# A change to a kernel

A Trainium2 kernel in raw Bass. Each change is traced through the code before it is run; then its result is given, and at the end why.

## The inputs

From the reference program:

~~~python
D_MODEL = 1024
BATCH = 1
SEQ = 128
DEPTH = 1
DEC_BATCH = 1
DEC_SEQ = 512
PAST_LEN = 128
GRID_W = 64
HEAD_DIM = 64
N_Q_HEADS = 8
N_KV_HEADS = 2
GQA_GROUP = N_Q_HEADS // N_KV_HEADS
D_ATTN = N_Q_HEADS * HEAD_DIM
D_KV = N_KV_HEADS * HEAD_DIM
RWKV_HEAD = 64
N_RWKV_HEADS = 8
D_RWKV = N_RWKV_HEADS * RWKV_HEAD
DECAY_LORA = 32
AAA_LORA = 32
GATE_LORA = 96
D_RWKV_IN = 3 * D_RWKV + 2 * DECAY_LORA + 2 * AAA_LORA + GATE_LORA
D_IN = D_ATTN + 2 * D_KV + D_RWKV_IN
D_MIX = D_ATTN + D_RWKV
RWKV_SPLITS = [D_RWKV, 2 * D_RWKV, 3 * D_RWKV, 3 * D_RWKV + 2 * DECAY_LORA, 3 * D_RWKV + 2 * DECAY_LORA + 2 * AAA_LORA]
N_GROUPS = 4
EXPERTS_PER_GROUP = 4
N_EXPERTS = N_GROUPS * EXPERTS_PER_GROUP
TOP_K_FINE = 2
D_EXPERT = 512
Q_BLOCK = 128
ROPE_THETA = 10000.0
NORM_EPS = 1e-6
GN_EPS = 64e-5
DECAY_SCALE = 0.6065306597
kernel_name = 'hymba_gqa_rwkv7_hmoe_diffusion_step'
~~~

The reference program's inputs, by name, type and shape:

~~~text
x_prompt: float32 [1, 128, 1024]
x_sample: float32 [1, 512, 1024]
cache_k: float32 [1, 1, 128, 2, 64]
cache_v: float32 [1, 1, 128, 2, 64]
state_rwkv: float32 [1, 1, 2, 8, 64, 64]
c: float32 [1, 1024]
c_ctx: float32 [1024]
w_mod: float32 [1, 1024, 6144]
b_mod: float32 [1, 6144]
norm1_g: float32 [1, 1024]
norm2_g: float32 [1, 1024]
w_in: float32 [1, 1024, 2528]
mu_shift: float32 [1, 2, 1760]
q_norm_g: float32 [1, 64]
k_norm_g: float32 [1, 64]
w0: float32 [1, 2, 512]
w_lora_up: float32 [1, 2, 32, 512]
a0: float32 [1, 2, 512]
a_lora_up: float32 [1, 2, 32, 512]
g_lora_up: float32 [1, 96, 512]
k_k: float32 [1, 512]
k_a: float32 [1, 512]
r_k: float32 [1, 8, 64]
ln_x_g: float32 [1, 512]
ln_x_b: float32 [1, 512]
w_out: float32 [1, 1024, 1024]
router_c: float32 [1, 1024, 4]
router_c_b: float32 [1, 4]
router_f: float32 [1, 1024, 16]
router_f_b: float32 [1, 16]
exp_gate: float32 [1, 16, 1024, 512]
exp_up: float32 [1, 16, 1024, 512]
exp_down: float32 [1, 16, 512, 1024]
~~~

## The kernel

This version passes the check below. Parts that the changes do not touch are left out, as marked.

~~~python
from contextlib import ExitStack
import numpy as np
import concourse.bass as bass
from concourse import mybir
F32 = mybir.dt.float32
I32 = mybir.dt.int32
ACT = mybir.ActivationFunctionType
ALU = mybir.AluOpType
AX = mybir.AxisListType
P = 128
D = 1024
KT = D // P
# ... lines 13 to 21 left out
D_RWKV = 512
# ... lines 23 to 29 left out
NG, EPG, NE = 4, 4, 16
FE = 512
QROWS = 32
CAPQ = (4, 3, 5, 2, 2, 4, 2, 2, 4, 3, 3, 3, 3, 4, 2, 2)
FIXED = (1, 0)
STORED = sum(CAPQ) // 4 - 1
# ... lines 36 to 64 left out
    half, pos = q // C, q % C
# ... lines 66 to 120 left out
def build(nc, x_prompt, x_sample, cache_k, cache_v, state_rwkv, c, c_ctx, w_mod, b_mod, norm1_g, norm2_g, w_in,
# ... lines 122 to 125 left out
    with ctx:
# ... lines 127 to 133 left out
        ps = ctx.enter_context(nc.psum_tensor("ps", [P, 8, 512], F32))
        def view(at, *shape):
            n = int(np.prod(shape))
            assert at + n <= 53000, (at, n)
            v = arena[:, at:at + n]
            if len(shape) == 1:
                return v
            names = "abcdef"[:len(shape)]
            return v.rearrange("p (%s) -> p %s" % (" ".join(names), " ".join(names)), **dict(zip(names, shape)))
# ... lines 143 to 166 left out
        LORA_AT = top[0]
# ... lines 168 to 186 left out
        CB = top[0]
# ... lines 188 to 193 left out
        xg_d = nc.dram_tensor("gathered_tokens", (SPARE_ROW + P, D), F32, kind="Internal").ap()
        yg_d = nc.dram_tensor("expert_outputs", (NR * P, D), F32, kind="Internal").ap()
        mod_d = nc.dram_tensor("mod_scratch", (2, 4 * D), F32, kind="Internal").ap()
        MIX_SUMS_END = R + 4 * T + T + PAST + 8 * NC4 * T + 2 * NTT * D_RWKV + 24 * P + T + 120
        at = R
        xs = view(at, NTT, D); at += NTT * D
        w_low = view(at, KT, LORA_IN + GATE_LORA)
        small_at = at + 3300; at += 4 * D
# ... lines 202 to 206 left out
        htmp = view(at, 2, D); at += 2 * D
# ... lines 208 to 243 left out
        def landed(what):
            return 16 * turn_in_slot[what]
# ... lines 246 to 270 left out
        ksq = view(R + NTT * D + 640, NC4, T)
# ... lines 272 to 276 left out
        qn = view(R + NTT * D, NTT, 640)
        sq = qn
        hss, hrs = view(R + NTT * D + 3200, NTT, 10), view(R + NTT * D + 3250, NTT, 10)
# ... lines 280 to 420 left out
        with nc.Block() as block:
            @block.sync
            def _(sp):
# ... lines 424 to 426 left out
                for n, (what, slot) in enumerate(order1):
                    src, w = chunk_of(what)
                    if held_by[what]:
# ... lines 430 to 432 left out
                        elif kind == "qkv":
                            sp.wait_ge(qkv_mm, 2 * NTT)
                        elif kind == "rw":
# ... lines 436 to 442 left out
                    for e in ZERO_BEHIND.get(n, ()):
# ... lines 444 to 482 left out
            def _(act):
# ... lines 484 to 486 left out
                act.dma_start(brows[0:2 * KT, :], b_mod[0, 0:2 * D].rearrange("(k p) -> k p", p=P)).then_inc(ld_bg, 16)
# ... lines 488 to 589 left out
            def _(dve):
                ch = Chain(dve, dve1)
                dve.memset(rstd, 1.0).then_inc(ones_set, 1)
                def scaled(tt):
                    one = slice(tt, tt + 1)
                    dve.wait_ge(act1, tt + 1)
                    dve.tensor_scalar(ssq[:, one], ssq[:, one], 1.0 / D, EPS, ALU.mult, ALU.add).then_inc(var_ok, 1)
# ... lines 597 to 752 left out
            def _(pe):
                def four_columns(bank, what, row=0, first=True, last=True):
                    pe.wait_ge(ld_ring[slot_of(what)], landed(what))
# ... lines 756 to 773 left out
                def q_project(tt, half):
# ... lines 775 to 778 left out
                    if tt == 0:
                        pe.wait_ge(ld_ring[slot_of(("qkv", half))], landed(("qkv", half)))
# ... lines 781 to 818 left out
                pe.wait_ge(ld_ring[slot_of(("rw", 3))], landed(("rw", 3)))
# ... lines 820 to 855 left out
                def beside_last(k):
# ... lines 857 to 860 left out
                    for tt in VALUES_BESIDE.get(k, ()):
# ... lines 862 to 884 left out
                for n, e in list(enumerate(E_ORDER))[N_LOW:]:
                    what = ("rw", e // 4)
                    if n in (2, 6, 10):
                        pe.wait_ge(ld_ring[slot_of(what)], landed(what))
# ... lines 889 to 903 left out
                    for J in MOD2_AT.get(n, ()):
                        mod2(J)
            @block.sync
            def _(sp):
# ... lines 908 to 911 left out
                sp.dma_start(yg_d[STORED * P:, :].rearrange("p (h n) -> p h n", n=512),
# ... lines 913 to 1154 left out
            def _(dve):
# ... lines 1156 to 1167 left out
                def product(n, k):
# ... lines 1169 to 1175 left out
                    elif k == 1:
                        dve.tensor_tensor(K__, K__, by_chunk(rws[:, 4 + c4, :]), ALU.mult).then_inc(bk_ok, 1)
                    elif k == 2:
# ... lines 1179 to 1188 left out
                    elif k == 3:
                        dve.tensor_tensor(B__, B__, ei, ALU.mult)
                    elif k == 4:
# ... lines 1192 to 1320 left out
        shift2, gate1, gain2 = (view(CHM + n * CHUNK, 2, D) for n in (8, NCH, NCH + 2))
# ... lines 1322 to 1338 left out
        with nc.Block() as block:
            @block.sync
            def _(sp):
                assert steps_until(1, 0, 2) <= 2 and steps_until(0, 0, 4) <= 4
                assert steps_until(1, 7, NCH) <= 6 and steps_until(1, 4, 7) <= 8
                for s in range(2, STEPS):
# ... lines 1345 to 1348 left out
                    for k, done in enumerate((d1_mm, l5_mm, d2_mm)):
# ... lines 1350 to 1356 left out
                        elif s in (4, 5):
# ... lines 1358 to 1393 left out
            def _(pe):
# ... lines 1395 to 1435 left out
                def right_sides(s):
                    S, u = state_in(s), UV[s % 2]
                    for z in range(2):
# ... lines 1439 to 1441 left out
                        elif s:
# ... lines 1443 to 1683 left out
                                dve.tensor_tensor(by_head(S1), by_head(S1), pc_, ALU.mult).then_inc(s_ok[z], 1)
                            else:
                                dve.tensor_tensor(by_head(S1), by_head(sn), pc_, ALU.mult).then_inc(s_ok[z], 1)
                    for z in range(2):
                        if visited(z, s):
                            q = token_half(z, s)
                            ya = rows(ytok, q)[:, chunk_at(z, s) // 2]
                            dve.wait_ge(y_mm, s + 1)
                            dve.wait_ge(y_ok[1 - z], last_step(1 - z, chunk_at(z, s)) + 1)
                            dve.tensor_tensor(ya, ya, rows(ps, q)[:, BY, :].rearrange("q (h n) -> q h n", n=C), ALU.add).then_inc(y_ok[z], 1)
        HALF = NC4 * T
        rwT, yn = view(CB, NC4, T), view(CB + HALF, NCH, NC4, C)
        catT = [attnX, rwT]
        WOUT = CHM
        h2 = [view(P + D, D), view(P, D), view(CB + HALF + 2 * D, D), view(CB + HALF + D, D), view(CB + HALF, D)]
        XS = 53000 - NTT * D
        xs2 = view(XS, NTT, D)
        gate2 = view(XS - 2 * D, 2, D)
        RING, PIECE = XS - 2 * D - 9 * KT * FE, KT * FE
        h2T = view(CB + HALF + 3 * D, 2, 4, P)
        def h2T_of(tt, k4):
            return h2T[:, tt % 2] if k4 else rwT[:, :, tt * P:(tt + 1) * P]
        assert YACC + NCH * NC4 * C <= XS - 2 * D and RING >= CB + HALF
        wg = [view(RING + j * PIECE, KT, FE) for j in (1, 8, 5)]
        wu = [view(RING + j * PIECE, KT, FE) for j in (2, 3, 6)]
# ... lines 1709 to 1714 stand in the diff
            w = exp_gate[0, e] if isinstance(e, int) else exp_gate[0][bass.ds(e, 1)].squeeze(0)
            return w.rearrange("(p k) n -> p k n", p=P)
        def up_of(e):
            w = exp_up[0, e] if isinstance(e, int) else exp_up[0][bass.ds(e, 1)].squeeze(0)
            return w.rearrange("(p k) n -> p k n", p=P)
        def down_of(e):
            w = exp_down[0, e] if isinstance(e, int) else exp_down[0][bass.ds(e, 1)].squeeze(0)
# ... lines 1722 to 1727 stand in the diff
            return eng.value_load(plan_i[0:1, NE + n:NE + n + 1], min_val=0, max_val=(NE - 1) * T)
        xg = [view(P, D), view(CB + D, D)]
        SEGS = [[(0, 0, 0, 2), (1, 2, 0, 2)], [(0, 0, 2, CAPQ[0] - 2), (1, CAPQ[0] - 2, 2, CAPQ[1] - 2)]] + [[] for _ in range(NR - 2)]
        for n in range(len(FIXED), NE):
            at, to = sum(CAPQ[:n]), sum(CAPQ[:n + 1])
            for r in range(at // 4, (to - 1) // 4 + 1):
                lo, hi = max(at, 4 * r), min(to, 4 * r + 4)
                SEGS[r].append((n, lo - 4 * r, lo - at, hi - lo))
        assert all(sum(nq for _, _, _, nq in one) == 4 for one in SEGS)
        FIRST_ROUND = [min(r for r in range(NR) if n in [i for i, _, _, _ in SEGS[r]]) for n in range(NE)]
        LAST_ROUND = [max(r for r in range(NR) if n in [i for i, _, _, _ in SEGS[r]]) for n in range(NE)]
        def load_rows(eng, r):
            for n, c0, q0, nq in SEGS[r]:
                if n < len(FIXED):
                    src = xg_d[FIXED[n] * T + QROWS * q0:FIXED[n] * T + QROWS * (q0 + nq), :]
                else:
                    src = xg_d[bass.ds(row_at(eng, n) + QROWS * q0, QROWS * nq), :]
                eng.dma_start(xg[r % 2][QROWS * c0:QROWS * (c0 + nq)], src).then_inc(ld_first, 16)
        def rows_landed(r):
            return 16 * sum(len(one) for one in SEGS[:r + 1]) if r < 2 else 16 * (r // 2)
        lv = [LORA_AT]
        def small_view(*shape):
            v = view(lv[0], *shape)
            lv[0] += int(np.prod(shape))
            assert lv[0] <= LORA_AT + 4 * D_RWKV
# ... lines 1753 to 1771 left out
        part_logits = view(P + 2 * D, 2, P)
        assert P + 2 * D + 2 * P <= _CONST["ones"][0]
# ... lines 1774 to 1784 left out
        scattered.append(sem("scattered_2"))
        parts_ok = act5
        ld_cols, rw_ok, base_mm, x2a_ok, h2c_ok = sem("ld_mod_columns"), sem("route_w_ok"), sem("base_mm"), sem("x2_half_ok"), sem("turned_half_ok")
        attn_read, row_ok = sem("attn_read"), sem("row_numbers_ok")
        BATCHES = ((0, 3), (3, 4), (4, NTT))
        RANK_PLACE = ((0, 64), (1, 128), (5, 0))
        def logit_bank(tt):
            return (0, 0, 1, 1, 5)[tt]
        def part_at(tt):
            return 2 * P + (tt % 2) * P
        yo, hid, xgT, sg, hidT = view(CB, D), view(CB + 2 * D, FE), view(P + D, KT, P), view(P + 2 * D, FE), view(LORA_AT + 4 * D_RWKV, 4, P)
        assert CB + 2 * D + FE <= RING and P + 2 * D + FE <= _CONST["prio"][0] and lv[0] <= LORA_AT + 4 * D_RWKV
        (xgT_mm, xgT_ok, g6_mm, u6_mm, sg_ok, hsg_ok, hid_ok, hT6_mm, hT6_ok, y6_mm, yo_ok) = (sem(n) for n in (
            "xgT_mm", "xgT_ok", "gate_mm", "up_mm", "sig6_ok", "gsig_ok", "hid_ok", "hidT_mm", "hidT_ok", "down_mm",
            "yo_ok"))
        over_ok = sem("over_ok")
        (o_rows, o_gate, o_up, o_down, o_xt, o_xo, o_gm, o_um, o_sg, o_hs, o_hid, o_ht, o_ho, o_ym, o_ya, o_yv) = (sem(n) for n in (
            "o_rows", "o_gate_w", "o_up_w", "o_down_w", "o_turned", "o_turn_ok", "o_gate_mm", "o_up_mm", "o_sig", "o_gsig", "o_hid",
            "o_hid_mm", "o_hidT", "o_down_mm", "o_y_act", "o_y_dve"))
        GA, UP, XT0, HT, Y0 = 0, 1, 2, 4, 5
        OSLOT = 2
        assert LAST_ROUND[NE - 3] == STORED - 1 and NE % 3 == 1 and STORED % 2 and FIRST_ROUND[NE - 2] == STORED
        iota = view(LORA_AT - P, P)
        early_ok, ld_iota, m7_ok, oh_mm, oh_ok, f_mm, y7, st7 = (sem(n) for n in (
            "early_rows_ok", "ld_iota", "weights_by_row", "weights_turned", "weights_by_slot", "final_mm", "y7", "st7"))
# ... lines 1810 to 1817 stand in the diff
        def y_rows(r):
            return xg[1] if r == STORED - 1 else y_last if r == STORED else yo
        def hid_turned(r):
            return hidT_next if r == STORED - 1 else hidT
        by_row = [sq.rearrange("p a b -> p (a b)")[:, 0:P], sq.rearrange("p a b -> p (a b)")[:, P:],
                  sq2.rearrange("p a b -> p (a b)")[:, 0:P], sq2.rearrange("p a b -> p (a b)")[:, P:]]
        one_choice = view(CB + 2 * D + FE, P)
        slot_a, slot_b = view(LORA_AT + 5 * D_RWKV, P), xg[0][:, 0:512].rearrange("p (c t) -> p c t", t=P)
        assert CB + 2 * D + FE + P <= RING and KT * (NG + NE) + NG + NE + 2 * NTT + 2 * NC4 * NCH >= 2 * P
        rel = small_view(2, 2, NTT)
        ORDER7 = [(tt, half) for half in range(2) for tt in (1, 2, 3, 0, 4)]
        BANKS7 = (0, 1, 2, 3, 4, 7)
        BATCH_IN, BATCHES7 = {9: 0, 10: 1}, ((0, 1, 2, 3), (4,))
        def by_slot(tt):
            return slot_b[:, tt] if tt < 4 else slot_a
        def down_bank(r):
            return XT0 if r == STORED - 1 else Y0
        o_by_slot, o_by_row = flat0[:, 0:NTT * P].rearrange("p (t s) -> p t s", s=P), flat0[:, D:D + NTT * P].rearrange("p (t s) -> p t s", s=P)
        o_scaled = flat0[:, 2 * D:3 * D]
        def halves7(v):
            return v.rearrange("p (h n) -> p h n", h=2)
        def tiles_of(r):
            if len(SEGS[r]) == 1:
                return [(0, P, SEGS[r][0][0])]
            w = 64 if all(nq == 2 for _, _, _, nq in SEGS[r]) else 32
# ... lines 1843 to 1845 left out
        with nc.Block() as block:
            @block.sync
            def _(sp):
# ... lines 1849 to 1852 left out
                for a, i in enumerate((2, 1)):
                    for cc in range(2):
                        sp.dma_start(mod_cols[:, a, cc, :], mod_d[cc, D * i:D * (i + 1)].rearrange("(k p) -> p k", p=P),
                                     allow_slow_non_contiguous=True).then_inc(ld_cols, 16)
                for i, dst, done in ((2, gain2, ld_m2), (1, shift2, ld_m2), (3, gate2, ld_g2b)):
                    for cc in range(2):
                        sp.dma_start(dst[:, cc, :], mod_d[cc, D * i:D * (i + 1)].partition_broadcast(P)).then_inc(done, 16)
                sp.dma_start(wu[0], exp_up[0, FIXED[0]].rearrange("(p k) n -> p k n", p=P)).then_inc(ld_u[0], 16)
                sp.wait_ge(cat_ok, NTT)
                for n in range(2):
                    sp.dma_start(wg[n], gate_of(FIXED[n])).then_inc(ld_g[n], 16)
                sp.wait_ge(scattered[0], 96)
                sp.wait_ge(scattered[1], 32)
                load_rows(sp, 0)
                sp.wait_ge(mix_mm, 2 * NTT)
                sp.dma_start(wu[1], up_of(FIXED[1])).then_inc(ld_u[1], 16)
                sp.wait_ge(attn_read, 1)
                sp.dma_start(wd[0], down_of(FIXED[0])).then_inc(ld_d[0], 16)
                sp.wait_ge(h2_ok, NTT)
                sp.wait_ge(table_ok, 1)
                sp.wait_ge(scattered[2], 32)
                load_rows(sp, 1)
                e = expert_at(sp, 2)
                sp.dma_start(wg[2], gate_of(e)).then_inc(ld_g[2], 16)
                sp.dma_start(wu[2], up_of(e)).then_inc(ld_u[2], 16)
                sp.dma_start(wd[1], down_of(FIXED[1])).then_inc(ld_d[1], 16)
                sp.dma_start(wd[2], down_of(e)).then_inc(ld_d[2], 16)
                sp.dma_start(iota, consts[:, NCONST + 8 * C:]).then_inc(ld_iota, 16)
                order = sorted((3 * FIRST_ROUND[n] + (0, 1, 5)[k], n, k) for n in range(3, NE) for k in range(3))
                for _, n, k in order:
                    r = LAST_ROUND[n - 3]
                    e = expert_at(sp, n)
                    if k == 0:
                        sp.wait_ge(g6_mm, r + 1)
                        sp.dma_start(wg[n % 3], gate_of(e)).then_inc(ld_g[n % 3], 16)
                    elif k == 1:
# ... lines 1889 to 1896 stand in the diff
                for n, (tt, half) in enumerate(ORDER7):
                    sp.wait_ge(y7, n + 1)
                    store(tt, half)
                sp.wait_ge(over_ok, 1)
                more = n_over(sp)
                with sp.If(more > 0):
                    sp.wait_ge(y6_mm, NR + 1)
                    sp.wait_ge(st7, 32 * NTT)
                    with sp.Fori(0, NOV) as j:
                        with sp.If(j < more):
                            e = sp.value_load(over_i[0:1, bass.ds(j + 1, 1)], min_val=0, max_val=NE - 1)
                            sp.wait_ge(o_gm, j + 1)
                            sp.dma_start(wg[OSLOT], gate_of(e)).then_inc(o_gate, 16)
# ... lines 1910 to 1916 stand in the diff
                    sp.wait_ge(st7, 64 * NTT)
                sp.wait_ge(st7, 32 * NTT)
            @block.gpsimd
            def _(pool):
                for b, (t0, t1) in enumerate(BATCHES):
                    pool.wait_ge(slot_ok, b + 1)
                    for tt in range(t0, t1):
                        for r in range(2):
                            pool.indirect_dma_start(
                                out=xg_d, out_offset=bass.IndirectOffsetOnAxis(ap=slot_i[:, r * NTT + tt:r * NTT + tt + 1], axis=0),
                                in_=h2[tt], in_offset=None).then_inc(scattered[b], 16)
                pool.wait_ge(scattered[2], 32)
                pool.wait_ge(row_ok, 1)
                pool.wait_ge(ld_u[2], landed(2))
                for r in range(2, NR):
                    pool.wait_ge(xgT_mm, r - 1)
                    pool.indirect_dma_start(
                        out=xg[r % 2], out_offset=None, in_=xg_d,
                        in_offset=bass.IndirectOffsetOnAxis(ap=row_i[:, r:r + 1], axis=0)).then_inc(ld_xg[r % 2], 16)
                pool.wait_ge(early_ok, 1)
                pool.wait_ge(y_st, 16 * STORED)
                for tt in (1, 2, 3, 0, 4):
                    for r, dst in enumerate((yA, yB)):
                        pool.indirect_dma_start(
                            out=dst[tt], out_offset=None, in_=yg_d,
                            in_offset=bass.IndirectOffsetOnAxis(ap=back_i[:, r * NTT + tt:r * NTT + tt + 1], axis=0)).then_inc(got[tt], 16)
            @block.scalar
            def _(act):
# ... lines 1945 to 1985 left out
                def sigmoid(r):
                    act.wait_ge(g6_mm, r + 1)
                    act.activation(sg, ps[:, GA, :], ACT.Sigmoid).then_inc(sg_ok, 1)
                def x_out(r):
                    act.wait_ge(xgT_mm, r + 1)
                    act.activation(xgT, ps[:, XT0:XT0 + 2, :].rearrange("p b (k t) -> p (b k) t", t=P), ACT.Copy).then_inc(xgT_ok, 1)
# ... lines 1992 to 1997 left out
                def h_out(r):
                    act.wait_ge(hT6_mm, r + 1)
                    act.activation(hid_turned(r), ps[:, HT, :].rearrange("p (k t) -> p k t", t=P), ACT.Copy).then_inc(hT6_ok, 1)
                def y_store(r):
                    act.wait_ge(yo_ok, r + 1)
                    act.dma_start(yg_d[r * P:(r + 1) * P, :], y_rows(r)).then_inc(y_st, 16)
                sum_squares(0)
                sum_squares(1)
                x2_turned(0)
                sum_squares(2)
                logits_out(0)
                x2_turned(1)
                logits_out(1)
                x2_turned(2)
                logits_out(2)
                half_squares(3, 0)
                x2_turned(3, (0,))
                half_squares(3, 1)
                x2_turned(3, (1,))
                root_square(3)
                logits_out(3)
                half_squares(4, 0)
                x2_turned(4, (0,))
                half_squares(4, 1)
                x_out(0)
                root_square(4)
                logits_out(4)
                sigmoid(0)
# ... lines 2026 to 2033 stand in the diff
                        x_out(r + 1)
                    if r < STORED - 1:
                        y_store(r - 1)
                    h_out(r)
                    if r == STORED - 1:
                        y_store(r - 1)
                    if r in BATCH_IN:
                        oh_out(BATCH_IN[r])
                    if r == STORED - 1:
                        y_store(r)
                act.wait_ge(over_ok, 1)
                more = n_over(act)
                with act.If(more > 0):
                    act.wait_ge(y7, 2 * NTT)
                    with act.Fori(0, NOV) as j:
                        with act.If(j < more):
                            row = act.value_load(over_i[0:1, bass.ds(j + 1 + NOV, 1)], min_val=0, max_val=SPARE_ROW)
                            act.dma_start(xg[0], xg_d[bass.ds(row, P), :]).then_inc(o_rows, 16)
                            act.wait_ge(o_xt, j + 1)
                            act.activation(xgT, ps[:, XT0:XT0 + 2, :].rearrange("p b (k t) -> p (b k) t", t=P), ACT.Copy).then_inc(o_xo, 1)
                            act.wait_ge(o_gm, j + 2)
                            act.activation(sg, ps[:, GA, :], ACT.Sigmoid).then_inc(o_sg, 1)
                            act.wait_ge(o_ht, j + 1)
                            act.activation(hidT, ps[:, HT, :].rearrange("p (k t) -> p k t", t=P), ACT.Copy).then_inc(o_ho, 1)
                            act.wait_ge(o_ym, j + 2)
                            act.activation(yo[:, 0:512], ps[:, Y0, :], ACT.Copy).then_inc(o_ya, 1)
# ... lines 2060 to 2064 left out
            def _(pe):
# ... lines 2066 to 2077 left out
                def mix_half(tt, half, k4, js=range(NC4)):
# ... lines 2079 to 2084 left out
                    elif tt == NTT - 1 and half and NC4 - 1 in js:
# ... lines 2086 to 2095 left out
                def x2_turn(tt, halves=(0, 1)):
                    if tt == 0:
                        pe.wait_ge(cat_ok, NTT)
                    elif 0 in halves:
# ... lines 2100 to 2178 left out
                mix_half(4, 0, 0, (0,))
                x2_turn(3, (1,))
                part_logits_of(3, (0,))
                mix_half(4, 0, 0, (1,))
                part_logits_of(3, (1,))
                mix_half(4, 0, 0, (2,))
                logits_of(3)
                mix_half(4, 0, 0, (3,))
                mix_half(4, 1, 0, (0, 1))
                ranks(1)
                mix_half(4, 1, 0, (2, 3))
                pe.wait_ge(cat_ok, NTT)
                mix_half(4, 0, 1)
                mix_half(4, 1, 1)
                x2_turn(4, (0,))
                part_logits_of(4, (0,))
                x2_turn(4, (1,))
                def x_turn(r):
                    pe.wait_ge(ld_xg[r % 2] if r > 1 else ld_first, rows_landed(r))
                    for k in range(KT):
                        mm = pe.transpose(ps[:, XT0 + k // 4, (k % 4) * P:(k % 4 + 1) * P], xg[r % 2][:, k::KT], ident)
                    mm.then_inc(xgT_mm, 1)
                def products(r, w, b, k0, k1):
                    for k in range(k0, k1):
                        for c, m, n in tiles_of(r):
# ... lines 2204 to 2212 stand in the diff
                    for w, b, which, done in ((wg, GA, "gate", g6_mm), (wu, UP, "up", u6_mm)):
                        weights_landed(r, which)
                        products(r, w, b, 0, KT).then_inc(done, 1)
                def h_turn(r):
                    pe.wait_ge(hid_ok, r + 1)
                    for k in range(4):
                        mm = pe.transpose(ps[:, HT, k * P:(k + 1) * P], hid[:, k::4], ident)
                    mm.then_inc(hT6_mm, 1)
                def oh_turn(b):
                    pe.wait_ge(m7_ok, b + 1)
                    if b:
                        pe.wait_ge(oh_ok, b)
                    for a, n in enumerate(BATCHES7[b]):
                        mm = pe.transpose(ps[:, 7, a * P:(a + 1) * P], by_row[a], ident)
                    mm.then_inc(oh_mm, 1)
                def late_rows(n, tt, half):
                    pe.matmul(ps[:, BANKS7[n % 6], :], by_slot(tt), y_last[:, 512 * half:512 * half + 512], start=True, stop=True).then_inc(f_mm, 1)
                def down(r):
                    weights_landed(r, "down")
                    pe.wait_ge(hT6_ok, r + 1)
                    if r == STORED - 1:
                        pe.wait_ge(xgT_ok, NR)
                    elif r:
                        pe.wait_ge(yo_ok, min(r, STORED - 1))
# ... lines 2237 to 2243 stand in the diff
                x_turn(0)
                part_logits_of(4, (1,))
                pe.wait_ge(slot_ok, 2)
                pe.wait_ge(xgT_ok, 1)
                weights_landed(0, "gate")
                products(0, wg, GA, 0, 1)
                logits_of(4)
                products(0, wg, GA, 1, 4)
                ranks(2)
# ... lines 2253 to 2270 stand in the diff
                        oh_turn(BATCH_IN[r])
                down(STORED - 1)
                gate_up(STORED)
                h_turn(STORED)
                down(STORED)
                pe.wait_ge(oh_ok, 2)
                pe.wait_ge(yo_ok, STORED)
                for n, (tt, half) in enumerate(ORDER7):
                    if tt == 1:
                        pe.wait_ge(yo_ok, STORED + 1 + half)
                    if n >= 6:
                        pe.wait_ge(y7, n - 5)
                    late_rows(n, tt, half)
                pe.wait_ge(over_ok, 1)
                more = n_over(pe)
                with pe.If(more > 0):
                    for one in (o_gm, o_um, o_ym, o_acc):
                        pe.nop().then_inc(one, 1)
                    pe.wait_ge(y7, 2 * NTT)
                    with pe.Fori(0, NOV) as j:
                        with pe.If(j < more):
                            pe.wait_ge(o_acc, j * NTT + 1)
                            pe.wait_ge(o_rows, j * 16 + 16)
                            for k in range(KT):
                                mm = pe.transpose(ps[:, XT0 + k // 4, (k % 4) * P:(k % 4 + 1) * P], xg[0][:, k::KT], ident)
                            mm.then_inc(o_xt, 1)
                            pe.wait_ge(o_xo, j + 1)
                            pe.wait_ge(o_gate, j * 16 + 16)
                            for k in range(KT):
                                mm = pe.matmul(ps[:, GA, :], xgT[:, k, :], wg[OSLOT][:, k, :], start=(k == 0), stop=(k == KT - 1))
                            mm.then_inc(o_gm, 1)
                            pe.wait_ge(o_up, j * 16 + 16)
                            for k in range(KT):
                                mm = pe.matmul(ps[:, UP, :], xgT[:, k, :], wu[OSLOT][:, k, :], start=(k == 0), stop=(k == KT - 1))
                            mm.then_inc(o_um, 1)
                            pe.wait_ge(o_hid, j + 1)
                            for k in range(4):
                                mm = pe.transpose(ps[:, HT, k * P:(k + 1) * P], hid[:, k::4], ident)
                            mm.then_inc(o_ht, 1)
                            pe.wait_ge(o_ho, j + 1)
# ... lines 2311 to 2317 stand in the diff
                            for tt in range(NTT):
                                mm = pe.transpose(ps[:, XT0 + tt // 4, (tt % 4) * P:(tt % 4 + 1) * P], o_by_row[:, tt], ident)
                            mm.then_inc(o_mt, 1)
                            pe.wait_ge(o_oh, j + 1)
                            pe.wait_ge(o_ya, j + 1)
                            pe.wait_ge(o_yv, j + 1)
                            for tt in range(NTT):
                                if tt >= 2:
                                    pe.wait_ge(o_acc, j * NTT + tt)
                                for half in range(2):
                                    mm = pe.matmul(ps[:, (GA, Y0)[tt % 2] + half, :], o_by_slot[:, tt], yo[:, 512 * half:512 * half + 512],
                                                   start=True, stop=True)
                                mm.then_inc(o_fm, 1)
            @block.vector
            def _(dve):
                ch = Chain(dve, dve5)
                def bc(v, n):
                    return v.unsqueeze(2).to_broadcast([P, v.shape[1], n])
                def tile_of(v, tt):
                    return v[:, 2 * tt:2 * tt + 2].rearrange("p a b c -> p (a b) c")
                def centre(tt):
                    ya, gm = tile_of(yacc, tt), gmean[:, 8 * tt:8 * tt + 8]
                    ch(dve.tensor_reduce(gm, ya, AX.X, ALU.add))
                    ch(dve.tensor_scalar(gm, gm, 1.0 / C, None, ALU.mult))
                    dve.tensor_tensor(ya, ya, bc(gm, C), ALU.subtract).then_inc(gm_ok, 1)
                def spread(tt):
# ... lines 2344 to 2379 left out
                def stretches(r):
                    for n, c0, q0, nq in SEGS[r]:
                        c = c0
                        while c < c0 + nq:
                            wide_ = min(c0 + nq - c, (4, 1, 2, 1)[c])
                            yield n, QROWS * (q0 - c0), slice(QROWS * c, QROWS * (c + wide_))
# ... lines 2386 to 2414 left out
                def scale_of(tt):
# ... lines 2416 to 2420 left out
                    dve.tensor_scalar(ssq[:, tt:tt + 1], ssq[:, tt:tt + 1], 1.0 / D, EPS, ALU.mult, ALU.add).then_inc(v2_ok, 1)
# ... lines 2422 to 2598 left out
                def result_rows():
# ... lines 2600 to 2612 left out
                    ch(dve.tensor_tensor(limit_f, limit_f, back_f, ALU.mult))
                    lookup(back_f, outE)
                    ch(dve.tensor_tensor(back_f, back_f, limit_f, ALU.add))
                    ch(dve.tensor_tensor(back_f, back_f, slot_f, ALU.add))
                    ch(dve.scalar_tensor_tensor(back_f, far_f, 64.0, back_f, ALU.mult, ALU.add))
                    ch(dve.tensor_scalar(limit_f, back_f, float(NR * P - 1), None, ALU.min))
                    dve.tensor_copy(back_i[:, :], limit_f.rearrange("p r t -> p (r t)")).then_inc(early_ok, 1)
                    for i in range(2):
                        ch(dve.tensor_scalar(rel[:, i], back_f, -float((STORED + i) * P), None, ALU.add))
                def weigh(t0, t1):
                    ts = slice(t0, t1)
                    dve.wait_ge(e2_ok, 1)
                    ch(dve.tensor_reduce(gsum[:, ts], expc[:, ts], AX.X, ALU.add))
                    ch(dve.tensor_scalar(m1f[:, ts], e2[:, ts], 1.0, None, ALU.add))
                    ch(dve.tensor_tensor(m1f[:, ts], m1f[:, ts], gsum[:, ts], ALU.mult))
                    ch(dve.reciprocal(wsel[:, 0, ts], m1f[:, ts]))
                    ch(dve.tensor_tensor(wsel[:, 1, ts], wsel[:, 0, ts], e2[:, ts], ALU.mult))
                def weight_of(step, to, i, tt):
                    step(dve.scalar_tensor_tensor(to, iota, rel[:, i, 0, tt:tt + 1], wsel[:, 0, tt:tt + 1].to_broadcast([P, P]), ALU.is_equal, ALU.mult))
                    step(dve.scalar_tensor_tensor(one_choice, iota, rel[:, i, 1, tt:tt + 1], wsel[:, 1, tt:tt + 1].to_broadcast([P, P]), ALU.is_equal, ALU.mult))
                    return dve.tensor_tensor(to, to, one_choice, ALU.add)
                def weights_by_row(b):
                    dve.wait_ge(ld_iota, 16)
                    if b:
                        dve.wait_ge(oh_mm, b)
# ... lines 2638 to 2646 stand in the diff
                    cols = slice(512 * half, 512 * half + 512)
                    dve.wait_ge(f_mm, n + 1)
                    dve.tensor_tensor(yA[tt][:, cols], yA[tt][:, cols], ps[:, BANKS7[n % 6], :], ALU.add).then_inc(y7, 1)
                def gated_hidden(r):
                    dve.wait_ge(sg_ok, r + 1)
                    dve.tensor_tensor(sg, sg, ps[:, GA, :], ALU.mult).then_inc(hsg_ok, 1)
                def hidden(r):
                    gated_hidden(r)
                    up_hidden(r)
                def up_hidden(r):
                    dve.wait_ge(hsg_ok, r + 1)
                    dve.wait_ge(u6_mm, r + 1)
                    dve.tensor_tensor(hid, sg, ps[:, UP, :], ALU.mult).then_inc(hid_ok, 1)
                def slot_gates(r):
                    if r == STORED:
                        dve.wait_ge(g6_mm, NR)
                    elif r == STORED - 1:
                        dve.wait_ge(xgT_mm, NR)
                    elif r:
                        dve.wait_ge(y_st, 16 * r)
                    ch(dve.tensor_scalar(y_rows(r), gate2[:, 0], of_prompt[:, 0, r:r + 1], None, ALU.mult))
                    ch(dve.scalar_tensor_tensor(y_rows(r), gate2[:, 1], of_prompt[:, 1, r:r + 1], y_rows(r), ALU.mult, ALU.add))
                def y_half(r, half):
                    cols = slice(512 * half, 512 * half + 512)
                    return dve.tensor_tensor(y_rows(r)[:, cols], y_rows(r)[:, cols], ps[:, down_bank(r) + half, :], ALU.mult)
                def y_out(r):
                    dve.wait_ge(y6_mm, r + 1)
                    y_half(r, 0)
                    y_half(r, 1).then_inc(yo_ok, 1)
                hidden(0)
                prompt_slots()
# ... lines 2678 to 2685 stand in the diff
                        result_rows()
# ... lines 2687 to 2701 stand in the diff
                early_sum(3)
                dve.wait_ge(y6_mm, NR + 1)
                y_half(STORED, 1).then_inc(yo_ok, 1)
                early_sum(0)
                final(0)
                final(1)
                early_sum(4)
                for n in range(2, 2 * NTT):
                    final(n)
                dve.wait_ge(over_ok, 1)
                more = n_over(dve)
                with dve.If(more > 0):
                    with dve.Fori(0, NOV) as j:
                        with dve.If(j < more):
                            dve.wait_ge(o_sg, j + 1)
                            dve.tensor_tensor(sg, sg, ps[:, GA, :], ALU.mult).then_inc(o_hs, 1)
                            dve.wait_ge(o_hs, j + 1)
                            dve.wait_ge(o_um, j + 2)
                            dve.tensor_tensor(hid, sg, ps[:, UP, :], ALU.mult).then_inc(o_hid, 1)
                            dve.wait_ge(o_ym, j + 2)
                            dve.tensor_copy(yo[:, 512:], ps[:, Y0 + 1, :]).then_inc(o_yv, 1)
                            done = [0]
                            def step(ins):
                                done[0] += 1
                                ins.then_inc(o_dv, 1)
# ... lines 2727 to 2731 left out
                            for tt in range(NTT):
# ... lines 2733 to 2735 left out
                                step(dve.tensor_tensor(halves7(o_scaled), halves7(gate2[:, cc]), ps[:, (GA, Y0)[tt % 2]:(GA, Y0)[tt % 2] + 2, :], ALU.mult))
# ... lines 2737 to 2742 left out
_OUTS = [((1, T_CTX, D), 'float32'), ((1, T_LAT, D), 'float32'), ((1, 1, T_CTX, NKV, HD), 'float32'),
# ... lines 2744 to 2761 left out
~~~

## The check

Each version is built for the chip and then run in the instruction-level simulator with its race detector on. The run must end, and the outputs must be finite and agree with the reference within bounds. A version can fail by a data race, a semaphore race, a deadlock, NaN or inf, wrong values, a read of memory that it has not written, or a refusal by the build. The simulator fills memory that was never written with NaN and refuses most reads of bytes that still belong to an earlier tile. The race detector takes semaphore waits and drains, with what follows from them, as order. Queue order serves between TensorE's matmuls and transposes, except in the row-tile case below; on another engine it does not order a compute instruction's write after an earlier compute instruction's read, whatever the distance. It also counts as data races, when nothing orders them, two engines on one PSUM bank and 32-partition quadrant, reads included; two matmuls from different row tiles of one tiling mode into one bank and quadrant; and two Pool instructions in which different Q7 cores both read or both write the same 16 partitions, the cores being counted from each operand's start partition. A wait on an engine's compute instruction covers its earlier compute instructions. Most reads of SBUF or PSUM bytes last written under another tensor's name are refused, padding included.

## Change 1, to the kernel above

~~~diff
--- before.py
+++ after.py
@@ -1709,6 +1709,9 @@
         wd = [view(RING + j * PIECE, 4, D) for j in (7, 4, 0)]
         assert CB + HALF + 4 * D <= RING + PIECE and CB + 2 * HALF <= RING + PIECE and RING + 3 * PIECE <= CHM
         assert CHM + 2 * KT * 512 <= RING + 6 * PIECE and CHM + (NCH + 4) * CHUNK + HALF <= RING + 8 * PIECE
+        wd_late = [view(RING + 8 * PIECE, 4, D), view(RING + 3 * PIECE, 4, D)]
+        def wd_of(n):
+            return wd[n % 3] if n < NE - 2 else wd_late[n - NE + 2]
         ld_g, ld_u, ld_d = ([sem(f"{n}_{u}") for u in range(3)] for n in ("ld_gate_w", "ld_up_w", "ld_down_w"))
         ld_xg, ld_first, y_st = [sem("ld_xg_0"), sem("ld_xg_1")], sem("ld_first_rows"), sem("y_stored")
         def gate_of(e):
@@ -1722,6 +1725,10 @@
             return w.rearrange("(p k) n -> p k n", p=P)
         def landed(n):
             return 16 * (n // 3 + 1)
+        def down_landed(n):
+            if n < NE - 2:
+                return ld_d[n % 3], landed(n)
+            return (ld_g, ld_u)[n - NE + 2][1], landed(NE - 3) + 16
         def expert_at(eng, n):
             return eng.value_load(plan_i[0:1, n:n + 1], min_val=0, max_val=NE - 1)
         def row_at(eng, n):
@@ -1810,8 +1817,7 @@
         got = [sem(f"gathered_{tt}") for tt in range(NTT)]
         o_m, o_mt, o_oh, o_fm, o_acc, o_dv, o_end = (sem(n) for n in (
             "o_by_row", "o_turned_w", "o_by_slot", "o_final_mm", "o_added", "o_dve", "o_end"))
-        row_parts = [wg[1].rearrange("p k n -> p (k n)")[:, D * i:D * (i + 1)] for i in range(4)]
-        row_parts += [wu[1].rearrange("p k n -> p (k n)")[:, D * i:D * (i + 1)] for i in range(4)]
+        row_parts = [wd[2][:, i] for i in range(4)] + [wd[0][:, i] for i in range(4)]
         yA, yB = row_parts[0:NTT], row_parts[NTT:] + [xg[1], yo]
         flat0 = wg[0].rearrange("p k n -> p (k n)")
         y_last, hidT_next = flat0[:, 0:D], xg[0][:, 512:].rearrange("p (k t) -> p k t", t=P)
@@ -1889,8 +1895,11 @@
                         sp.wait_ge(u6_mm, r + 1)
                         sp.dma_start(wu[n % 3], up_of(e)).then_inc(ld_u[n % 3], 16)
                     else:
-                        sp.wait_ge(y6_mm, r + 1)
-                        sp.dma_start(wd[n % 3], down_of(e)).then_inc(ld_d[n % 3], 16)
+                        if n < NE - 2:
+                            sp.wait_ge(y6_mm, r + 1)
+                        else:
+                            sp.wait_ge(g6_mm if n == NE - 2 else u6_mm, STORED)
+                        sp.dma_start(wd_of(n), down_of(e)).then_inc(down_landed(n)[0], 16)
                 def store(tt, half):
                     dst, cols = y_prompt[0] if tt == 0 else y_sample[0, (tt - 1) * P:tt * P, :], slice(512 * half, 512 * half + 512)
                     sp.dma_start(dst[:, cols], yA[tt][:, cols]).then_inc(st7, 16)
@@ -1910,7 +1919,7 @@
                             sp.wait_ge(o_um, j + 1)
                             sp.dma_start(wu[OSLOT], up_of(e)).then_inc(o_up, 16)
                             sp.wait_ge(o_ym, j + 1)
-                            sp.dma_start(wd[OSLOT], down_of(e)).then_inc(o_down, 16)
+                            sp.dma_start(wd_late[0], down_of(e)).then_inc(o_down, 16)
                     sp.wait_ge(o_end, 1)
                     for tt, half in ORDER7:
                         store(tt, half)
@@ -2026,8 +2035,8 @@
                 act.wait_ge(d2_ok, 1)
                 act.activation(expc, expc, ACT.Exp)
                 act.activation(e2, e2, ACT.Exp).then_inc(e2_ok, 1)
+                x_out(1)
                 h_out(0)
-                x_out(1)
                 for r in range(1, NR):
                     sigmoid(r)
                     if r + 1 < NR:
@@ -2204,9 +2213,11 @@
                             mm = pe.matmul(ps[c:c + m, b, :], xgT[:, k, c:c + m], w[n % 3][:, k, :], start=(k == 0), stop=(k == KT - 1))
                     return mm
                 def weights_landed(r, which):
-                    landed_ = {"gate": ld_g, "up": ld_u, "down": ld_d}[which]
+                    landed_ = {"gate": ld_g, "up": ld_u}.get(which)
                     for n, _, q0, _ in SEGS[r]:
-                        if q0 == 0:
+                        if q0 == 0 and which == "down":
+                            pe.wait_ge(*down_landed(n))
+                        elif q0 == 0:
                             pe.wait_ge(landed_[n % 3], landed(n))
                 def gate_up(r):
                     pe.wait_ge(xgT_ok, r + 1)
@@ -2237,7 +2248,7 @@
                     for half in range(2):
                         for k in range(4):
                             for c, m, n in tiles_of(r):
-                                mm = pe.matmul(ps[c:c + m, down_bank(r) + half, :], hid_turned(r)[:, k, c:c + m], wd[n % 3][:, k, half * 512:(half + 1) * 512],
+                                mm = pe.matmul(ps[c:c + m, down_bank(r) + half, :], hid_turned(r)[:, k, c:c + m], wd_of(n)[:, k, half * 512:(half + 1) * 512],
                                                start=(k == 0), stop=(k == 3))
                         if half or r == STORED:
                             mm.then_inc(y6_mm, 1)
@@ -2253,18 +2264,16 @@
                 products(0, wg, GA, 4, KT).then_inc(g6_mm, 1)
                 weights_landed(0, "up")
                 products(0, wu, UP, 0, KT).then_inc(u6_mm, 1)
+                x_turn(1)
                 h_turn(0)
                 pe.wait_ge(slot_ok, 3)
-                down(0)
-                x_turn(1)
                 for r in range(1, STORED):
                     gate_up(r)
                     x_turn(r + 1)
                     if r == STORED - 1:
                         pe.wait_ge(hT6_ok, r)
                         h_turn(r)
-                    if r > 1:
-                        down(r - 1)
+                    down(r - 1)
                     if r < STORED - 1:
                         h_turn(r)
                     if r in BATCH_IN:
@@ -2311,7 +2320,7 @@
                             pe.wait_ge(o_down, j * 16 + 16)
                             for half in range(2):
                                 for k in range(4):
-                                    mm = pe.matmul(ps[:, Y0 + half, :], hidT[:, k, :], wd[OSLOT][:, k, half * 512:(half + 1) * 512],
+                                    mm = pe.matmul(ps[:, Y0 + half, :], hidT[:, k, :], wd_late[0][:, k, half * 512:(half + 1) * 512],
                                                    start=(k == 0), stop=(k == 3))
                             mm.then_inc(o_ym, 1)
                             pe.wait_ge(o_m, j + 1)
@@ -2638,9 +2647,13 @@
                     for a, n in enumerate(BATCHES7[b]):
                         ch(weight_of(ch, by_row[a], 0, n))
                     dve.tensor_copy(one_choice[:, 0:1], by_row[0][:, 0:1]).then_inc(m7_ok, 1)
-                def early_sum(tt):
+                def both_choices(tt):
                     dve.wait_ge(got[tt], 32)
                     ch(dve.scalar_tensor_tensor(yA[tt], yB[tt], e2[:, tt:tt + 1], yA[tt], ALU.mult, ALU.add))
+                def early_sum(tt):
+                    both_choices(tt)
+                    with_token(tt)
+                def with_token(tt):
                     ch(dve.scalar_tensor_tensor(yA[tt], yA[tt], wsel[:, 0, tt:tt + 1], xs2[:, tt, :], ALU.mult, ALU.add))
                 def final(n):
                     tt, half = ORDER7[n]
@@ -2678,8 +2691,6 @@
                 hot = overflow_table()
                 overflow_rows(hot)
                 dve.wait_ge(ld_g2b, 32)
-                slot_gates(0)
-                y_out(0)
                 for r in range(1, STORED):
                     hidden(r)
                     if r == 2:
@@ -2687,15 +2698,15 @@
                         weigh(0, NTT)
                     if r in BATCH_IN:
                         weights_by_row(BATCH_IN[r])
-                    if r > 1:
-                        slot_gates(r - 1)
-                        y_out(r - 1)
+                    slot_gates(r - 1)
+                    y_out(r - 1)
                 slot_gates(STORED - 1)
                 y_out(STORED - 1)
                 gated_hidden(STORED)
                 slot_gates(STORED)
+                both_choices(1)
                 up_hidden(STORED)
-                early_sum(1)
+                with_token(1)
                 early_sum(2)
                 dve.wait_ge(y6_mm, NR)
                 y_half(STORED, 0).then_inc(yo_ok, 1)
~~~

### Trace

1. The diff in order.
 - `wd_late`, `wd_of`: experts 14 and 15 take their down weights from ring pieces 8 and 3.
 - `down_landed`: their semaphores become `ld_g[1]` and `ld_u[1]`.
 - `row_parts`: `yA`/`yB` move from `wg[1]`, `wu[1]` to `wd[2]`, `wd[0]`.
 - SP: new waits and destinations for the late down loads; the overflow down load goes to `wd_late[0]`.
 - ACT: `x_out(1)` before `h_out(0)`.
 - PE: `weights_landed` and `down` use the new names; `x_turn(1)` before `h_turn(0)`; `down(0)` goes after `gate_up(1)`/`x_turn(2)`; the overflow matmul reads `wd_late[0]`.
 - DVE: `early_sum` is split; `slot_gates(0)`, `y_out(0)` go after `hidden(1)`; `both_choices(1)` comes before `up_hidden(STORED)`.

2. Rounds. `sum(CAPQ)` is 48, so there are 12 rounds and STORED = 11. The segments are: round 0 experts 0,1; round 1 experts 0,1,2; round 2 expert 2; 3: 3,4; 4: 5; 5: 6,7; 6: 8; 7: 9,10; 8: 10,11; 9: 11,12; 10: 13; 11: 14,15. The asserts (LAST_ROUND[13] = 10, FIRST_ROUND[14] = 11) agree.

3. Are pieces 8 and 3 free for the late loads? Piece 8 is `wg[1]`, used by gates 1, 4, 7, 10, 13; the last read is in round 10. SP waits `g6_mm` >= 11, which is the increment of round 10's gate product. Piece 3 is `wu[1]`, last read by round 10's up product, and `u6_mm` >= 11 covers it. PIECE = 4096 words and a `[4, D]` view is 4096 words, so each fits exactly. Closed.

4. Counts. `ld_g[1]` gets 16 for each of 1, 4, 7, 10, 13, which is 80; the late load makes 96. `landed(13)+16` = 16*5+16 = 96, and the same holds for `ld_u[1]`. Could the late increments satisfy the wait for 80? They are issued after `g6_mm`/`u6_mm` reach 11, and PE passed the waits for 80 before those products. Round 11 has q0 = 0 for both experts, so both are waited for. `ld_d[0]` still reaches 80 for expert 12, and `ld_d[2]` 64 for expert 11.

5. Load order on SP at the end: keys 30 (gate 13), 31, 32 (down 12), 33, 33, 34, 34 (gates and ups 14, 15), 35 (down 13, `y6_mm` >= 9), 38, 38. `down(8)` runs in PE's iteration 9, ahead of anything that needs expert 13. The late pair needs only `gate_up(10)`, which needs expert 13's gate and up, issued earlier. No cycle.

6. Are `wd[2]` and `wd[0]` free for the gathers? Their last reads are experts 11 and 12 in `down(9)`. Pool waits `y_st` >= 176, the full count of eleven stores. Store 10 waited `yo_ok` >= 11, whose DVE work waited `y6_mm` >= 11, later on PE than `down(9)`. SP no longer writes either piece after expert 12, and that load was waited for by PE. `down(11)` reads pieces 8 and 3, apart from every `yA`/`yB` row. `wd[2][:, i]` is `[P, D]`, the same shape as the old row. Rows number 4+4 plus `xg[1]` and `yo`, ten for NTT = 5.

7. Overflow path. `yA` now lives partly in piece 0, so loading `wd[2]` would destroy it; the new target is piece 8. SP waits `y6_mm` >= 13: rounds 0 to 10 give 11 and round 11 gives 2, so `down(11)` is done. The `o_ym`, `o_down` pacing is unchanged. `o_by_row`, `o_scaled` are in `wg[0]`, piece 1, apart.

8. Start of PE: up product 0, `x_turn(1)`, `h_turn(0)`, `slot_ok` 3, `gate_up(1)`, `x_turn(2)`, `down(0)`, `h_turn(1)`. Does `x_turn(1)` collide in banks 2, 3? PE waited `xgT_ok` >= 1 before the gate product, so ACT's read is over, and the later `logits_of(4)` and `ranks(2)` are placed in bank 5. Is `xgT` overwritten under product 0? `x_out(1)` waits `xgT_mm` >= 2, signalled after the up product; matmuls complete in program order by the Trainium skill's TensorE page. Closed.

9. Could `x_turn(1)` block forever? It needs `ld_first` >= 16*(2+3) = 80. SP issues those loads after `h2_ok`, `table_ok`, `scattered[2]`. DVE's `hidden(0)` needs `u6_mm` 1 and `sg_ok` 1, both given by work ahead of `x_turn(1)`. The lines that raise `table_ok` and `slot_ok` are left out; no printed line makes them need `h_turn(0)`.

10. Delayed `down(0)`. It waits `hT6_ok` >= 1 from `h_out(0)`, which ACT issues after `x_out(1)`, whose transposes precede `h_turn(0)` on PE. Bank 4: `h_turn(1)` follows that same wait. `hidT`: `h_out(1)` waits for `h_turn(1)`, after `down(0)`. `hid`: `hidden(1)` writes after `u6_mm` 2, past `h_turn(0)`. Banks 0, 1: `gate_up(1)` follows `hid_ok` >= 1, so DVE's reads are done. Banks 5, 6 follow `slot_ok` 3 as required.

11. First trips across engines. ACT at r=1: sigmoid(1), `x_out(2)`, `y_store(0)`. PE's `x_turn(2)` needs gather 2, which needs `xgT_mm` 1, and `gate_up(1)` already waited `xgT_ok` 2. DVE: `hidden(1)`, `slot_gates(0)`, `y_out(0)` on `y6_mm` 1; this frees `y_store(0)`. At r=2 `slot_gates(1)` waits `y_st` 16 and `down(1)` waits `yo_ok` 1. A middle trip, r=5, has the old shape. At r=10 PE waits `hT6_ok` 10, turns, then runs `down(9)`. Loads of down 3 wait `y6_mm` 2, met by `down(1)` at r=2, before `down(3)` at r=4.

12. `both_choices(1)` before `up_hidden(11)`: does it create a cycle? It waits `got[1]` 32, fed by Pool after `early_ok` and `y_st` 176. ACT's `y_store(10)` needs `yo_ok` 11, given by DVE's preceding `y_out(10)`. Nothing there needs `h_turn(11)`. `with_token(1)` reads what `both_choices(1)` wrote; both go through the chain `ch`, whose class is left out, as the former adjacent pair did. `sg` and `hid` share no bytes with rows 1. `y_last` is still written after `g6_mm` 12.

13. Weighing. No fault found. The riskiest new access is the gathers writing `wd[2]`/`wd[0]` while `down(11)` may still be pending; `pool.wait_ge(y_st, 16 * STORED)`, with `wd_of` sending round 11 elsewhere, closes it. Some risk remains in left-out lines (`table_ok`, hidden scratch). The forecast is a pass.

Verdict before the run: it passes the check (chance of passing: 88 in 100).

### Result

The version passed the check. It also gave the right result on a Trainium2 chip.

## Why change 1 passed

A near version failed with a semaphore race:

~~~text
SemaphoreRace: PE (I-8255) waits for semaphore $157 ld_down_w_0 >= 80, which can be met by SP (I-6644) (incremented it to 80) and also by SP (I-6749) (incremented it to 96): on hardware the wait may pass after either.
~~~

From that version to this one:

~~~diff
--- before.py
+++ after.py
@@ -1726,4 +1726,8 @@
         def landed(n):
             return 16 * (n // 3 + 1)
+        def down_landed(n):
+            if n < NE - 2:
+                return ld_d[n % 3], landed(n)
+            return (ld_g, ld_u)[n - NE + 2][1], landed(NE - 3) + 16
         def expert_at(eng, n):
             return eng.value_load(plan_i[0:1, n:n + 1], min_val=0, max_val=NE - 1)
@@ -1896,5 +1900,5 @@
                         else:
                             sp.wait_ge(g6_mm if n == NE - 2 else u6_mm, STORED)
-                        sp.dma_start(wd_of(n), down_of(e)).then_inc(ld_d[n % 3], 16)
+                        sp.dma_start(wd_of(n), down_of(e)).then_inc(down_landed(n)[0], 16)
                 def store(tt, half):
                     dst, cols = y_prompt[0] if tt == 0 else y_sample[0, (tt - 1) * P:tt * P, :], slice(512 * half, 512 * half + 512)
@@ -1916,5 +1920,5 @@
                             sp.dma_start(wu[OSLOT], up_of(e)).then_inc(o_up, 16)
                             sp.wait_ge(o_ym, j + 1)
-                            sp.dma_start(wd[OSLOT], down_of(e)).then_inc(o_down, 16)
+                            sp.dma_start(wd_late[0], down_of(e)).then_inc(o_down, 16)
                     sp.wait_ge(o_end, 1)
                     for tt, half in ORDER7:
@@ -2210,7 +2214,9 @@
                     return mm
                 def weights_landed(r, which):
-                    landed_ = {"gate": ld_g, "up": ld_u, "down": ld_d}[which]
+                    landed_ = {"gate": ld_g, "up": ld_u}.get(which)
                     for n, _, q0, _ in SEGS[r]:
-                        if q0 == 0:
+                        if q0 == 0 and which == "down":
+                            pe.wait_ge(*down_landed(n))
+                        elif q0 == 0:
                             pe.wait_ge(landed_[n % 3], landed(n))
                 def gate_up(r):
@@ -2315,5 +2321,5 @@
                             for half in range(2):
                                 for k in range(4):
-                                    mm = pe.matmul(ps[:, Y0 + half, :], hidT[:, k, :], wd[OSLOT][:, k, half * 512:(half + 1) * 512],
+                                    mm = pe.matmul(ps[:, Y0 + half, :], hidT[:, k, :], wd_late[0][:, k, half * 512:(half + 1) * 512],
                                                    start=(k == 0), stop=(k == 3))
                             mm.then_inc(o_ym, 1)
~~~

The riskiest point is which semaphore the two late down loads raise, and `return (ld_g, ld_u)[n - NE + 2][1], landed(NE - 3) + 16` keeps it right.

In the near version they raised `ld_d[n % 3]`, so expert 15 raised `ld_d[0]` to 96, released by `u6_mm` >= 11 (the waits SP passed earlier, such as `y6_mm` >= 9, cover no more of PE's down products than `down(8)`). PE's wait for expert 12, `ld_d[0]` >= 80, stands in `down(9)`, issued after `gate_up(10)` has raised `u6_mm` to 11. Nothing put the wait, or the landing of expert 12's load, before that load, which fits the message's 80 and 96: the fifth and sixth loads on `ld_d[0]` are expert 12's and expert 15's. `ld_d[2]` >= 64 did not share this: expert 11's wait is in `down(8)`, before `gate_up(10)`.

Now `ld_g[1]` and `ld_u[1]` go from 80 to 96. PE's waits for 80, for expert 13, stand in `gate_up(10)` ahead of the very products whose increments release the late loads. The waits for 96 come in `down(11)`.

The deciding rule comes from the message: a wait must not be satisfiable by a later, unordered increment. The Trainium skill's DMA page gives the chip-side reason: two DMAs in flight on one semaphore can fill the count before the first has landed.

The trace in hindsight. The forecast was right. Step 4 decided it: "PE passed the waits for 80 before those products" is exactly what the near version lacked for `ld_d[0]`. Recounted: 12 rounds; five loads of 16 make 80, then 96; `ld_first` 16*(2+3) = 80; `y6_mm` 11 + 2 = 13.

Steps 9 and 12 rested on left-out lines (the raisers of `table_ok` and `slot_ok`, and the class behind `ch`); the pass settles them for the checked run. Step 7 is right that loading `wd[2]` would overwrite `yA`; the near version still did so in its overflow path. Its failure there is not run.

To carry over. When DMA loads move to other buffers and are released earlier, check for each semaphore they raise that the consumer's wait for the previous count, or the landing of the loads which that wait counts, precedes the event that releases the new load.
